# A change to a kernel

A Trainium2 kernel in raw Bass. Each change is traced through the code before it is run; then its result is given, and at the end why.

## The inputs

From the reference program:

~~~python
D_MODEL = 1024
BATCH = 1
SEQ = 1024
DEPTH = 2
DEC_BATCH = 8
DEC_SEQ = 4
PAST_LEN = 256
PAGE_SIZE = 128
N_A_LAYERS = DEPTH // 2
N_B_LAYERS = DEPTH - N_A_LAYERS
N_HEADS = 16
HEAD_DIM = D_MODEL // N_HEADS
CONV_WIDTH = 31
D_FF = 256 * math.ceil(8 * D_MODEL / (3 * 256))
Q_BLOCK = 128
LOGIT_BIAS_INIT = -6.0
RMS_EPS = 1e-6
LN_EPS = 1e-5
kernel_name = 'yoco_conformer_conv_stick_breaking_step'
_drawn_inputs = setup_inputs
def setup_inputs(seed: int = 0) -> dict:
    key = jax.random.key(seed)
    ks = jax.random.split(key, 32)
    f32 = jnp.float32
    n_pages = PAST_LEN // PAGE_SIZE
    n_used = DEC_BATCH * n_pages
    n_phys = n_used + max(1, n_used // 4)
    hd = N_HEADS * HEAD_DIM
    def nrm(k, shape, scale=1.0):
        return jax.random.normal(k, shape, f32) * scale
    page_table = jax.random.permutation(ks[5], n_phys)[:n_used].reshape(DEC_BATCH, n_pages).astype(jnp.int32)
    return {
        'x_prompt': nrm(ks[0], (BATCH, SEQ, D_MODEL)),
        'x_sample': nrm(ks[1], (DEC_BATCH, DEC_SEQ, D_MODEL)),
        'state_conv': nrm(ks[2], (N_A_LAYERS, DEC_BATCH, CONV_WIDTH - 1, D_MODEL), 0.5),
        'cache_k': nrm(ks[3], (n_phys, PAGE_SIZE, N_HEADS, HEAD_DIM)),
        'cache_v': nrm(ks[4], (n_phys, PAGE_SIZE, N_HEADS, HEAD_DIM)),
        'page_table': page_table,
        'norm_mix': 1.0 + nrm(ks[6], (DEPTH, D_MODEL), 0.02),
        'norm_ffn': 1.0 + nrm(ks[7], (DEPTH, D_MODEL), 0.02),
        'conv_w_pw1': nrm(ks[8], (N_A_LAYERS, D_MODEL, 2 * D_MODEL), D_MODEL ** -0.5),
        'conv_b_pw1': nrm(ks[9], (N_A_LAYERS, 2 * D_MODEL), 0.02),
        'conv_w_dw': nrm(ks[10], (N_A_LAYERS, CONV_WIDTH, D_MODEL), CONV_WIDTH ** -0.5),
        'conv_b_dw': nrm(ks[11], (N_A_LAYERS, D_MODEL), 0.02),
        'conv_ln_g': 1.0 + nrm(ks[12], (N_A_LAYERS, D_MODEL), 0.02),
        'conv_ln_b': nrm(ks[13], (N_A_LAYERS, D_MODEL), 0.02),
        'conv_w_pw2': nrm(ks[14], (N_A_LAYERS, D_MODEL, D_MODEL), D_MODEL ** -0.5),
        'conv_b_pw2': nrm(ks[15], (N_A_LAYERS, D_MODEL), 0.02),
        'kv_norm': 1.0 + nrm(ks[16], (D_MODEL,), 0.02),
        'w_kv': nrm(ks[17], (D_MODEL, 2 * hd), D_MODEL ** -0.5),
        'w_q': nrm(ks[18], (N_B_LAYERS, D_MODEL, hd), 0.5 * D_MODEL ** -0.5),
        'w_o': nrm(ks[19], (N_B_LAYERS, hd, D_MODEL), hd ** -0.5),
        'b_logit': LOGIT_BIAS_INIT + nrm(ks[24], (N_B_LAYERS, N_HEADS), 0.5),
        'ffn_w_gate': nrm(ks[20], (DEPTH, D_MODEL, D_FF), D_MODEL ** -0.5),
        'ffn_w_up': nrm(ks[21], (DEPTH, D_MODEL, D_FF), D_MODEL ** -0.5),
        'ffn_w_down': nrm(ks[22], (DEPTH, D_FF, D_MODEL), D_FF ** -0.5),
        'final_norm': 1.0 + nrm(ks[23], (D_MODEL,), 0.02),
    }
def setup_inputs(seed=0):
    import zlib
    import numpy as np
    out = dict(_drawn_inputs(seed))
    spreads = {}
    factors = {'cache_k': 3.433,
     'norm_ffn': 3.001,
     'conv_ln_g': 3.802,
     'conv_ln_b': 4.125,
     'kv_norm': 8.21,
     'w_q': 2.948,
     'final_norm': 8.446,
     'conv_b_pw2': 4.222}
    for name, (base, spread) in spreads.items():
        noise = np.random.default_rng([zlib.crc32(name.encode()), seed]).standard_normal(out[name].shape)
        drawn = base * np.exp(spread * noise) if base else spread * noise
        out[name] = __import__('jax').numpy.asarray(drawn.astype(out[name].dtype))
    for name, factor in factors.items():
        out[name] = (out[name] * factor).astype(out[name].dtype)
    return out
~~~

## The kernel

This version passes the check below. Parts that the changes do not touch are left out, as marked.

~~~python
from contextlib import ExitStack
import numpy as np
import concourse.bass as bass
from concourse import mybir
F32 = mybir.dt.float32
F32R = mybir.dt.float32r
I32 = mybir.dt.int32
ALU = mybir.AluOpType
ACT = mybir.ActivationFunctionType
ds = bass.ds
P = 128
D = 1024
KC = D // P
SEQ = 1024
NB, NQ = 8, 4
NS = NB * NQ
T = SEQ + NS
NTG = 3
TG = T // NTG
# ... lines 20 to 22 left out
H, DH = 16, 64
W = 31
# ... lines 25 to 37 left out
QT = 512
# ... lines 39 to 41 left out
NZ = 4
# ... lines 43 to 56 left out
U_FFN1 = U_O2 + 8
# ... lines 58 to 67 left out
REST_TILE = {3: 0, 5: 1, 1: 2, 4: 0, 6: 1, 7: 2}
SMALL_REST = {0: 0, 2: P + 1}
REST_FREE = {0: -2, 1: -7, 2: -2, 3: 0, 4: 1, 5: 4, 7: 4}
OUT_CHUNK = {NCHUNK + 3: 0, PAIR - 1: 1}
class Segment:
    def __init__(self, qb, low, n, off):
        self.qb, self.low, self.n = qb, low, n
        self.off = off
        self.cols = slice(off, off + n * P)
        self.first, self.last = low + n == qb + 1, low == 0
def chunk(g):
    off, out = 0, []
    for qb, low, n in HEAD_CHUNKS[g % NCHUNK]:
        out.append(Segment(qb, low, n, off))
        off += n * P
    assert off == QT
# ... lines 84 to 92 left out
OUT_JOBS = [(u, tg) for u in range(KC) for tg in range(2)] + [(u, 2) for u in range(KC)]
# ... lines 94 to 100 left out
def wait_alone(eng, semaphore, value):
    eng.wait_ge(semaphore, value)
    eng.sem_inc(PASSED[0], 1)
# ... lines 104 to 107 left out
def build(nc, x_t, params, wstream, conv_state, cache_kt, cache_v, page_table, bias_row, bias_dec,
          y_t, u_tail, us_tail, k_t, v_nat, k_scr, q_scr):
# ... lines 110 to 112 left out
    def sb(name, shape, dt=F32, stack=None):
        return (stack or ctx).enter_context(nc.sbuf_tensor(name, shape, dt))
# ... lines 115 to 118 left out
    w_raw = sb("w_raw", [P, RAW, KC * P])
    wh = sb("wh", [P, RING, KC * P], F32R)
    wl = sb("wl", [P, RING, KC * P], F32R)
    par = sb("par", [P, NPAR])
    eps = sb("eps", [P, 2])
# ... lines 124 to 130 stand in the diff
    sq = sb("sq", [P, 2, TG])
    lnv = sb("lnv", [P, TG])
    xg = sb("xg", [P, 3, TG])
    q_dec = sb("q_dec", [P, KC, NB, 2 * NQ])
    with ExitStack() as r:
        cv = sb("cv", [P, KC, T], F32, r)
        us = sb("us", [P, KC, NB, SLOT], F32, r)
        ub = sb("ub", [P, PAD + SEQ], F32, r)
    with ExitStack() as r:
        hh = sb("hh", [P, 4, T], F32R, r)
        hl = sb("hl", [P, 4, T], F32R, r)
        sg = sb("sg", [P, 2, TG], F32, r)
    with ExitStack() as r:
        stage = sb("stage", [P, 2, T], F32, r)
        stage_h = sb("stage_h", [P, 2, SEQ], F32R, r)
# ... lines 146 to 159 stand in the diff
    with ExitStack() as r:
        kp = sb("kp", [P, 4, KC, P], F32, r)
        vp = sb("vp", [P, 4, D], F32, r)
        kn = sb("kn", [P, KC, NS], F32, r)
# ... lines 164 to 173 stand in the diff
    def rest(seg, first, n):
        if seg.qb in SMALL_REST:
            tile, base = small_rest, SMALL_REST[seg.qb]
        else:
            tile, base = rest_tiles[REST_TILE[seg.qb]], SEQ - (seg.qb + 1) * P
        return tile[:, base + first:base + first + n]
# ... lines 180 to 183 left out
    banks = [ctx.enter_context(nc.psum_tensor(f"bank{i}", [P, 512], F32)) for i in range(8)]
    A, B, DN = banks[0:3], banks[3:6], banks[6:8]
    Z, TB = banks[0:NZ], banks[NZ:6]
# ... lines 187 to 204 left out
    consts = sem("consts")
    const_steps = sem("const_steps")
    class Norm:
        def __init__(self, name):
# ... lines 209 to 211 left out
            self.ln = sem(name + "_ln")
# ... lines 213 to 215 left out
            self.ready = sem(name + "_ready")
    n_mix0, n_ffn0, n_kv, n_ffn1, n_fin = (Norm(n) for n in ("mix0", "ffn0", "kv", "ffn1", "fin"))
    class Requant:
        def __init__(self, name):
            self.rstd = None
            self.xg, self.hi, self.ready = sem(name + "_xg"), sem(name + "_hi"), sem(name + "_ready")
    n_mix1 = Requant("mix1")
    class Glu:
        done = sem("glu_done")
        sig = sem("glu_sig")
# ... lines 226 to 237 left out
        ln = sem("ln_ln")
# ... lines 239 to 242 left out
        ready = sem("ln_ready")
    class Lin:
        done = sem("lin_done")
        out = sem("lin_out")
        def __init__(self, index):
            self.base = index * NTG * KC
    l_pw2, l_k, l_v, l_q, l_o = (Lin(i) for i in range(5))
# ... lines 250 to 253 left out
    q_stored = [sem("q_stored0"), sem("q_stored1")]
# ... lines 255 to 265 left out
        add = sem("ffn_add")
# ... lines 267 to 269 left out
    f0, f1 = Ffn(0), Ffn(1)
    class Att:
        k_in = [sem("k_in0"), sem("k_in1")]
# ... lines 273 to 279 left out
        sig = sem("z_sigmoid")
# ... lines 281 to 288 left out
    class Dec:
        k_in = [sem(f"kp_in{i}") for i in range(4)]
# ... lines 291 to 293 left out
        one = sem("dec_one")
# ... lines 295 to 298 left out
        ln = sem("dec_ln")
# ... lines 300 to 310 left out
    def _(sp):
        def load_unit(u):
            wait_alone(sp, w_split, u + 1)
            sp.dma_start(w_raw[:, u % RAW], wstream[u]).then_inc(w_in[u % RAW], 16)
        def load_units(first, last):
            with sp.Fori(0, (last - first) // 4) as it:
                for s in range(4):
                    u = it * 4 + (first + s)
                    wait_alone(sp, w_split, u + 1)
                    sp.dma_start(w_raw[:, (first + s) % RAW], wstream[ds(u, 1)].rearrange("a p n -> (a p) n"))\
                      .then_inc(w_in[(first + s) % RAW], 16)
        load_units(0, UNITS_ATT)
        for n in range(2):
            sp.wait_ge(k_stored[n], 5 * 16 * (KC // 2))
        for n in range(6):
            sp.wait_ge(v_stored[n], 16 * (3 * KC // 6))
# ... lines 327 to 333 stand in the diff
                      .then_inc(Att.q_in[e], 16)
            wait_count(sp, Att.av, used)
            sp.dma_start(v_sb[:, :, 2 * DH * e:2 * DH * e + DH],
                         v_nat[0:SEQ, h * DH:h * DH + DH].rearrange("(b p) d -> p b d", p=P))\
              .then_inc(Att.v_in[e], 16)
        sp.wait_ge(q_stored[0], 4 * 16)
        sp.dma_start(b_sb[:], bias_row).then_inc(Att.b_in, 16)
        load_head(0, 0)
        for n in range(2):
            sp.wait_ge(q_stored[n], 4 * 16 * (KC // 2))
# ... lines 344 to 349 left out
        sp.wait_ge(Att.o_lo, H)
        sp.dma_start(pages[:], page_table).then_inc(Dec.page_in, 16)
        sp.dma_start(kn[:], k_t[:, SEQ:T].rearrange("(c p) t -> p c t", p=P)).then_inc(Dec.new_in, 16)
        sp.dma_start(vnew[:], v_nat[SEQ:T, :]).then_inc(Dec.new_in, 16)
        sp.dma_start(b_dec[:], bias_dec).then_inc(Dec.new_in, 16)
        sp.wait_ge(Dec.page_in, 16)
        def load_page(n, ring, cache, done, landed):
            page = sp.value_load(pages[0:1, n:n + 1], min_val=0, max_val=cache_v.shape[0] - 1)
            sp.wait_ge(done, n + 1)
            sp.dma_start(ring[:, n % 4], cache(page)).then_inc(landed[n % 4], 16)
        def load_keys(n):
            load_page(n, kp, lambda page: cache_kt[ds(page, 1)].rearrange("a p c k -> (a p) c k"), Dec.kz, Dec.k_in)
# ... lines 362 to 368 left out
        for j, (u, tg) in enumerate(OUT_JOBS):
            if tg != 1 and unit < min(U_O + u + 5 + (8 if tg == 2 else 0), U_FFN1 + 2):
# ... lines 371 to 378 left out
        while unit < U_FFN1 + 2:
            load_unit(unit)
            unit += 1
        load_units(U_FFN1 + 2, UNITS)
    @block.gpsimd
    def _(pool):
        pool.sem_inc(w_split, RAW)
# ... lines 386 to 392 stand in the diff
        pool.affine_select(out=ident[:], in_=ident[:], compare_op=ALU.not_equal, fill=1.0, base=0,
                           pattern=[[-1, P]], channel_multiplier=1).then_inc(consts, 1)
        pool.affine_select(out=neg_tri[:], in_=neg_tri[:], compare_op=ALU.is_ge, fill=0.0, base=0,
                           pattern=[[-1, P]], channel_multiplier=1).then_inc(consts, 1)
        pool.memset(ub[:, 0:PAD], 0.0).then_inc(consts, 1)
# ... lines 398 to 420 left out
        def decode_conv(part, chunks):
            count = part * 2 * W
            shape = [P, chunks.stop - chunks.start, NB, NQ]
            acc = cv[:, chunks, SEQ:T].rearrange("p c (b q) -> p c b q", q=NQ)
            def per_chunk(cols):
                return cols.unsqueeze(2).unsqueeze(3).to_broadcast(shape)
            bias = per_chunk(par[:, off["b_dw"] + chunks.start:off["b_dw"] + chunks.stop])
            pool.wait_ge(Glu.out, 3 + NTG * chunks.stop)
            for k in range(W):
# ... lines 430 to 435 left out
                pool.tensor_tensor(acc, tap, bias if k == 0 else acc, ALU.add).then_inc(Glu.dec, 1)
# ... lines 437 to 441 left out
        pool.wait_ge(n_kv.ready, NTG * KC)
        pool.memset(mask_src, MASKED).then_inc(Att.mask_src, 1)
        pool.wait_ge(Att.mask_src, 1)
        pool.affine_select(out=mask_src, in_=mask_src, compare_op=ALU.is_ge, fill=0.0, base=0,
                           pattern=[[1, P]], channel_multiplier=-1).then_inc(Att.mask_src, 1)
        for n in range(2):
            pool.wait_ge(k_stored[n], 5 * 16 * (KC // 2))
        for n in range(6):
            pool.wait_ge(v_stored[n], 16 * (3 * KC // 6))
        pool.memset(v_sb[:, :, DH:2 * DH], 0.0).then_inc(Att.v_zero, 1)
        def att_weights(g):
# ... lines 453 to 465 stand in the diff
                    (0, [[-NQ, NB], [0, 2], [0, NQ]], 1),
                    (-1, [[NQ, NB], [0, 2], [1, NQ]], -1))):
                for c in range(KC):
                    if n:
                        pool.wait_ge(done, c + 1)
                    pool.affine_select(out=v[:, c], in_=v[:, c], compare_op=ALU.is_ge, fill=0.0, base=base,
# ... lines 472 to 479 left out
        for u in range(U_O + 7, U_FFN1 + 2):
            split_unit(u)
        split_units(U_FFN1 + 2, UNITS)
    @block.scalar
    def _(act):
# ... lines 485 to 491 left out
        act.sem_inc(Glu.saved[0], 16)
        act.sem_inc(Glu.saved[1], 16)
        act.sem_inc(Ffn.hi, 2)
# ... lines 495 to 497 left out
        def inv_rms(n, tg, bank):
            if tg:
                act.wait_ge(n.rstd, tg)
            act.wait_ge(n.ms, tg + 1)
            act.activation(lnv[:], bank[:, 0:TG], ACT.Ln, bias=eps[:, 0:1]).then_inc(n.ln, 1)
            act.wait_ge(n.ln, tg + 1)
            act.activation(rstd[:, tgs(tg)], lnv[:], ACT.Exp, scale=-0.5).then_inc(n.rstd, 1)
        def split_norm(n, tg):
            for c in range(KC):
                j = tg * KC + c
                act.wait_ge(n.xg, j + 1)
                act.activation(xh[:, c, tgs(tg)], xg[:, j % 3], ACT.Copy).then_inc(n.hi, 1)
# ... lines 510 to 514 left out
        act.wait_ge(consts, 7)
        act.activation(ident_r[:], ident[:], ACT.Copy).then_inc(consts, 1)
# ... lines 517 to 522 left out
        act.wait_ge(n_mix0.ready, NTG * KC)
        def conv_chunk(it, u):
# ... lines 525 to 527 left out
            for k in range(taps):
                mm = act.activation(diag(k), ident[:], ACT.Copy, scale=pcol("w_dw", c * W + (W - taps + k)))
            mm.then_inc(Glu.diag, 1)
            for tg in range(NTG):
# ... lines 532 to 534 left out
                act.activation(sq[:, tg % 2], B[tg][:, 0:TG], ACT.Sigmoid, bias=pcol("b_pw1", c + KC))\
                   .then_inc(Glu.sig, 1)
# ... lines 537 to 556 left out
        def ln_tail(tg):
# ... lines 558 to 561 left out
            act.activation(lnv[:], DN[tg % 2][:, 0:TG], ACT.Ln, bias=eps[:, 1:2]).then_inc(Glu.ln, 1)
            act.wait_ge(Glu.ln, tg + 1)
            act.activation(rstd[:, tgs(tg)], lnv[:], ACT.Exp, scale=-0.5).then_inc(Glu.rstd, 1)
            for c in range(KC):
                j = tg * KC + c
                act.wait_ge(Glu.y, j + 1)
                if j >= 3:
                    act.wait_ge(Glu.ready, j - 2)
# ... lines 570 to 579 left out
        def residual_squares(l, n):
            for j, (u, tg) in enumerate(FOUR_FIRST):
                act.wait_ge(l.out, l.base + j + 7)
# ... lines 583 to 585 left out
        def ffn(f, n_next):
            def tile(it, jj, cc, parity, tg):
                j = it * 6 + (f.hidden + jj)
                act.wait_ge(f.up, j + 1)
                act.wait_ge(f.mul, j + 2)
                act.activation(sg[:, jj % 2], A[jj % 3][:, 0:TG], ACT.Silu).then_inc(f.silu, 1)
                act.wait_ge(f.mul, j + 4)
                act.activation(hh[:, 2 * parity + cc, tgs(tg)], B[jj % 3][:, 0:TG], ACT.Copy).then_inc(f.hi, 1)
            def group(it, parity, jobs=GROUP_JOBS):
                for jj, (cc, tg) in enumerate(jobs):
                    tile(it, jj, cc, parity, tg)
            group(0, 0, FIRST_GROUP_JOBS)
            with act.Fori(0, NG // 2) as it:
                act.wait_ge(f.down, it * 48 + (f.outs + 1))
                group(it * 2 + 1, 1)
                act.wait_ge(f.down, it * 48 + (f.outs + 25))
                group(it * 2 + 2, 0)
            for tg in range(NTG):
                for c in range(KC):
                    j = tg * KC + c
                    act.wait_ge(f.add, f.outs + 2 + 24 * (NG - 1) + j + 1)
                    square(n_next, j, x[:, c, tgs(tg)])
# ... lines 608 to 612 left out
        def project_out(l, out, scr, stored, scale):
            base = 0 if l is l_k else NTG * KC
            per_chunk = (4 + (out is not None)) * 16
            def store(c):
                act.wait_ge(l.out, l.base + 6 + tiles_until(PAIR_FIRST, c))
                act.wait_ge(kq_lo, base + tiles_until(PAIR_FIRST, c))
                if out is not None:
# ... lines 620 to 624 left out
            for j, (c, tg) in enumerate(PAIR_FIRST):
                if c >= 2 and tg == 0:
                    act.wait_ge(stored[c % 2], per_chunk * (c // 2))
                    if out is None:
                        act.wait_ge(q_bd, 2 * (c - 1))
                n = TG if tg < NTG - 1 else PT2
                act.wait_ge(l.done, l.base + j + 1)
# ... lines 632 to 637 left out
        def store_values(c):
            for i in range(3):
                n = 3 * c + i
                act.wait_ge(v_copy, n + 3)
                if i < 2:
                    act.dma_start(v_nat[i * QT:(i + 1) * QT, c * P:(c + 1) * P].rearrange("(b p) d -> p b d", p=P),
                                  vn[:, n % 6].rearrange("p (b d) -> p b d", d=P)).then_inc(v_stored[n % 6], 16)
                else:
                    act.dma_start(v_nat[SEQ:T, c * P:(c + 1) * P], vn[0:NS, n % 6, 0:P])\
                       .then_inc(v_stored[n % 6], 16)
        project_out(l_k, k_t, k_scr, k_stored, 1.0)
        for j, (c, tg) in enumerate(PAIR_LAST):
            if tg == 0 and c < 2:
                act.wait_ge(k_stored[c], 5 * 16 * (KC // 2))
            elif tg == 0:
                act.wait_ge(v_turn, 3 * (c - 1))
            act.wait_ge(l_v.done, l_v.base + j + 1)
# ... lines 655 to 657 left out
        for tg in range(NTG):
            split_norm(n_mix1, tg)
        store_values(KC - 2)
        store_values(KC - 1)
        act.wait_ge(v_turn, 3 * KC)
        project_out(l_q, None, q_scr, q_stored, float(DH) ** -0.5)
        def att_sigmoids(g):
# ... lines 665 to 671 stand in the diff
            act.wait_ge(Att.turn, g + 1)
            wait_count(act, Att.av, g + 1 - AT_TILES)
            act.activation(at_sb[:, g % AT_TILES], TB[g % 2][:], ACT.Copy).then_inc(Att.at[0], 1)
        def att_out(g):
            it, qt = g // PAIR, OUT_CHUNK[g % PAIR]
            act.wait_ge(Att.av, g + 1)
            act.activation(xh[:, it, qt * QT:(qt + 1) * QT], DN[qt][:], ACT.Copy).then_inc(Att.o_hi, 1)
# ... lines 679 to 687 left out
        def dec_softplus():
            for n, (i, rows) in enumerate(((2, NS), (1, P), (0, P))):
# ... lines 690 to 692 left out
                act.activation(ds_sb[0:rows, i], ds_sb[0:rows, i], ACT.Ln, bias=1.0).then_inc(Dec.ln, 1)
        def dec_weights():
            for n, (i, rows) in enumerate(((2, NS), (1, P), (0, P))):
                act.wait_ge(Dec.cum, 3)
                act.activation(da_sb[0:rows, i], Z[i][0:rows, :], ACT.Exp).then_inc(Dec.a, 1)
        def dec_out():
            act.wait_ge(Dec.pv, 4 + 2 * NB + KC)
            for e in range(2):
                rows = slice(DH * e, DH * e + DH)
                act.activation(xh[rows, :, SEQ:T].rearrange("p c (b q) -> p c b q", q=NQ),
                               DN[0][rows, :].rearrange("p (c b e q) -> p c b e q", c=KC, b=NB, e=2)[:, :, :, e],
                               ACT.Copy).then_inc(Dec.o_hi, 1)
        for j, (u, tg) in enumerate(OUT_JOBS):
            act.wait_ge(l_o.out, l_o.base + j + 7)
            square(n_ffn1, j, x[:, u, tgs(tg)])
            if j == max(DEC_SCORES):
                dec_softplus()
            elif j == DEC_CUM - 1:
# ... lines 711 to 720 stand in the diff
        for tg in range(NTG):
            inv_rms(n_fin, tg, B[tg])
        for tg in range(NTG):
            for c in range(KC):
                act.wait_ge(n_fin.xg, tg * KC + c + 1)
# ... lines 726 to 728 left out
    def _(v):
        v.sem_inc(Glu.out, 3)
        v.sem_inc(Glu.conv, 2 * CONV_OPS)
        v.sem_inc(Lin.out, 6)
        v.sem_inc(v_copy, 2)
        v.sem_inc(Ffn.mul, 3)
        v.sem_inc(Ffn.add, 2)
        v.sem_inc(Ffn.lo, 3)
        def clear_ssq(n):
            v.memset(ssq[:], 0.0).then_inc(n.ssq, 2)
        def add_square(n, tg, jj, base=0):
            v.wait_ge(n.sq, base + (jj + 1))
            v.wait_ge(n.ssq, base + (jj + 2))
            v.tensor_tensor(ssq[:, tgs(tg)], ssq[:, tgs(tg)], sq[:, jj % 2], ALU.add).then_inc(n.ssq, 1)
        def normalise(n, g_name, tg):
            if n.rstd is not None:
                v.wait_ge(n.rstd, tg + 1)
            for c in range(KC + 1):
                j = tg * KC + c
                if c < KC:
                    if j >= 3:
                        v.wait_ge(n.ready, j - 2)
                    v.scalar_tensor_tensor(out=xg[:, j % 3], in0=x[:, c, tgs(tg)], scalar=pcol(g_name, c),
                                           in1=rstd[:, tgs(tg)], op0=ALU.mult, op1=ALU.mult).then_inc(n.xg, 1)
                if c:
                    v.wait_ge(n.hi, j)
                    v.tensor_tensor(xl[:, c - 1, tgs(tg)], xg[:, (j - 1) % 3],
                                    xh[:, c - 1, tgs(tg)].bitcast(F32), ALU.subtract).then_inc(n.ready, 1)
# ... lines 757 to 761 left out
        for tg in range(NTG):
            normalise(n_mix0, "g_mix0", tg)
        v.wait_ge(us_in, 16)
        v.wait_ge(consts, 7)
        v.memset(ssq[:, 0:PAD], 0.0).then_inc(ub_pad, 1)
        v.wait_ge(ub_pad, 1)
        def glu_rows(half, u):
            c = half * 2 + u
            for tg in range(NTG):
                v.wait_ge(Glu.sig, c * NTG + (tg + 1))
# ... lines 772 to 813 left out
        def ln_scale(tg):
            v.wait_ge(Glu.rstd, tg + 1)
            for c in range(KC + 1):
# ... lines 817 to 820 left out
                if c:
                    v.wait_ge(Glu.hi, j)
                    v.tensor_tensor(xl[:, c - 1, tgs(tg)], xg[:, (j - 1) % 3],
                                    xh[:, c - 1, tgs(tg)].bitcast(F32), ALU.subtract).then_inc(Glu.ready, 1)
# ... lines 825 to 830 left out
        def residual(l, n, bias):
            clear_ssq(n)
            for j, (u, tg) in enumerate(FOUR_FIRST):
                xt = x[:, u, tgs(tg)]
                v.wait_ge(l.done, l.base + j + 1)
# ... lines 836 to 847 left out
        def ffn(f, n_next):
            def group(it, parity, jobs=GROUP_JOBS):
                for jj, (cc, tg) in enumerate(jobs):
                    j = it * 6 + (f.hidden + jj)
                    hidden = B[jj % 3][:, 0:TG]
                    v.wait_ge(f.silu, j + 1)
                    v.tensor_tensor(hidden, hidden, sg[:, jj % 2], ALU.mult).then_inc(f.mul, 1)
                    v.wait_ge(f.hi, j + 3)
                    slot = 2 * parity + cc
                    v.tensor_tensor(hl[:, slot, tgs(tg)], hidden, hh[:, slot, tgs(tg)].bitcast(F32),
                                    ALU.subtract).then_inc(f.lo, 1)
            def down(it):
                for c in range(KC):
                    for tg in range(NTG):
                        n = c * NTG + tg
                        v.wait_ge(f.down, it * 24 + (f.outs + n + 2))
                        v.tensor_tensor(x[:, c, tgs(tg)], DN[n % 2][:, 0:TG], x[:, c, tgs(tg)], ALU.add)\
                         .then_inc(f.add, 1)
            group(0, 0, FIRST_GROUP_JOBS)
            with v.Fori(0, NG // 2) as it:
                group(it * 2 + 1, 1)
                down(it * 2)
                group(it * 2 + 2, 0)
                down(it * 2 + 1)
            clear_ssq(n_next)
            for tg in range(NTG):
                for c in range(KC):
                    j = tg * KC + c
                    v.wait_ge(f.down, f.outs + (NG - 1) * 24 + j + 2)
                    v.tensor_tensor(x[:, c, tgs(tg)], DN[j % 2][:, 0:TG], x[:, c, tgs(tg)], ALU.add)\
                     .then_inc(f.add, 1)
                    if j:
                        add_square(n_next, (j - 1) // KC, j - 1)
            add_square(n_next, NTG - 1, NTG * KC - 1)
        ffn(f0, n_kv)
        for tg in range(NTG):
            normalise(n_kv, "g_kv", tg)
        def stage_lo(l, c, tg):
            n = TG if tg < NTG - 1 else PT2
            v.wait_ge(l.out, l.base + 6 + tiles_until(PAIR_FIRST, c, tg))
            if c >= 2 and tg == 0:
                v.wait_ge(k_stored[c % 2] if l is l_k else q_stored[c % 2], (5 if l is l_k else 4) * 16 * (c // 2))
            cols = slice(tg * TG, tg * TG + n)
            v.tensor_tensor(stage_l[:, c % 2, cols], stage[:, c % 2, cols], stage_h[:, c % 2, cols].bitcast(F32),
# ... lines 892 to 894 left out
        def values(chunks):
            for n in range(3 * chunks.start, 3 * chunks.stop):
# ... lines 897 to 899 left out
                if n % 3 < 2:
                    v.tensor_copy(vn[:, n % 6, :], DN[n % 2][:, :]).then_inc(v_copy, 1)
                else:
                    v.tensor_copy(vn[0:NS, n % 6, 0:P], DN[n % 2][0:NS, 0:P]).then_inc(v_copy, 1)
        values(slice(0, KC - 2))
        for tg in range(NTG):
            v.wait_ge(l_v.done, l_v.base + tiles_until(PAIR_LAST, KC - 1, tg))
# ... lines 907 to 912 stand in the diff
                for e in range(2):
                    rows = slice(DH * e, DH * e + DH)
                    v.tensor_copy(q_dec[rows, c, :, NQ * e:NQ * e + NQ],
                                  stage[rows, c % 2, SEQ:T].rearrange("p (b q) -> p b q", q=NQ)).then_inc(q_bd, 1)
        def att_rest(g):
# ... lines 918 to 921 left out
            for seg in chunk(g):
                if not seg.first:
                    v.wait_ge(Att.rest, g)
                initial = 1.0 if seg.first else rest(seg, (seg.low + seg.n) * P, 1)
                ins = v.tensor_tensor_scan(rest(seg, seg.low * P, seg.n * P)[:, ::-1], Z[g % NZ][:, seg.cols][:, ::-1],
                                           zero[:].to_broadcast([P, seg.n * P]), initial, ALU.mult, ALU.add)
            ins.then_inc(Att.rest, 1)
        def att_evict(g):
            v.wait_ge(Att.turn, g + 1)
            wait_count(v, Att.av, g + 1 - AT_TILES)
            v.tensor_copy(at_sb[:, g % AT_TILES], TB[g % 2][:]).then_inc(Att.at[1], 1)
        def att_out(g):
            it, qt = g // PAIR, OUT_CHUNK[g % PAIR]
            cols = slice(qt * QT, (qt + 1) * QT)
# ... lines 936 to 950 stand in the diff
        for slot in range(-LEAD, NATT):
            if 0 <= slot + 1 < NATT and (slot + 1) % 2:
                att_evict(slot + 1)
            if 0 <= slot + LEAD - 1 < NATT:
                att_rest(slot + LEAD - 1)
            if slot >= 0 and slot % PAIR in OUT_CHUNK:
                att_out(slot)
        def dec_max():
            for n, (i, rows) in enumerate(((2, NS), (1, P), (0, P))):
                v.wait_ge(Dec.z, 1)
                v.tensor_scalar(ds_sb[0:rows, i], Z[i][0:rows, :], CLIP, None, ALU.min).then_inc(Dec.clip, 1)
            for n, (i, rows) in enumerate(((2, NS), (1, P), (0, P))):
                v.wait_ge(Dec.ln, n + 1)
                v.tensor_tensor(ds_sb[0:rows, i], Z[i][0:rows, :], ds_sb[0:rows, i], ALU.max).then_inc(Dec.s, 1)
        def dec_out():
            v.wait_ge(Dec.o_hi, 2)
            for e in range(2):
                rows = slice(DH * e, DH * e + DH)
                v.tensor_tensor(xl[rows, :, SEQ:T].rearrange("p c (b q) -> p c b q", q=NQ),
                                DN[0][rows, :].rearrange("p (c b e q) -> p c b e q", c=KC, b=NB, e=2)[:, :, :, e],
                                xh[rows, :, SEQ:T].bitcast(F32).rearrange("p c (b q) -> p c b q", q=NQ),
                                ALU.subtract).then_inc(Dec.o_lo, 1)
        v.wait_ge(Att.a, NATT)
        clear_ssq(n_ffn1)
        for j, (u, tg) in enumerate(OUT_JOBS):
            xt = x[:, u, tgs(tg)]
            v.wait_ge(l_o.done, l_o.base + j + 1)
            v.tensor_tensor(xt, banks[3 + j % 3][:, 0:TG], xt, ALU.add).then_inc(l_o.out, 1)
            add_square(n_ffn1, tg, j)
            if j == max(DEC_SCORES):
# ... lines 981 to 988 stand in the diff
            v.wait_ge(n_fin.rstd, tg + 1)
            for c in range(KC):
                v.scalar_tensor_tensor(out=x[:, c, tgs(tg)], in0=x[:, c, tgs(tg)], scalar=pcol("g_final", c),
                                       in1=rstd[:, tgs(tg)], op0=ALU.mult, op1=ALU.mult).then_inc(n_fin.xg, 1)
    @block.tensor
    def _(pe):
        pe.sem_inc(w_done, RING)
        pe.sem_inc(Glu.sqr, 2)
        pe.sem_inc(Glu.taps, 1)
        pe.sem_inc(Dec.kz, 4)
        pe.sem_inc(Dec.pv, 4)
        pe.sem_inc(Ffn.down, 1)
        def unit_ready(u):
            pe.wait_ge(w_split, u + (1 + RAW))
        def project(slot, tg, bank, done, release, ready=None, between=None):
            out = bank[:, 0:TG]
            first = True
            for k in range(KC):
                if ready is not None:
                    pe.wait_ge(ready[0], ready[1] + k + 1)
                w = slice(k * P, (k + 1) * P)
                for i, (a, b) in enumerate(((wh, xh), (wh, xl), (wl, xh))):
                    mm = pe.matmul(out, a[:, slot, w], b[:, k, tgs(tg)], start=(k == 0 and i == 0),
                                   stop=(k == KC - 1 and i == 2))
                    if first and release:
                        mm.then_inc(w_done, 1)
                    first = False
                if between is not None:
                    between(k)
            if done is not None:
                mm.then_inc(done, 1)
        def mean_square(n, tg, bank, count):
            pe.wait_ge(n.ssq, 2 + count)
            pe.matmul(bank[:, 0:TG], mean_w[:], ssq[:, tgs(tg)], start=True, stop=True).then_inc(n.ms, 1)
        def linear(l, first_unit, jobs, ready, after=None):
            for j, (u, tg) in enumerate(jobs):
                if tg == 0:
                    unit_ready(first_unit + u)
                pe.wait_ge(l.out, l.base + j + 1)
                release = j == 0 or jobs[j - 1] == (u - 1, NTG - 1)
                new_group = ready is not None and j == jobs.index((0, tg))
                project((first_unit + u) % RING, tg, banks[j % 6], l.done, release, (ready, tg * KC) if new_group else None)
                if after is not None:
                    after(j)
        pe.wait_ge(consts, 7)
        for tg in range(NTG):
            mean_square(n_mix0, tg, A[tg], (tg + 1) * KC)
        def conv_chunk(it, u):
            unit_ready(it * 4 + 2 * u)
            unit_ready(it * 4 + (2 * u + 1))
            for tg in range(NTG):
                pe.wait_ge(Glu.out, it * (2 * NTG) + (u * NTG + tg + 1))
                ready = (n_mix0.ready, tg * KC) if u == 0 else None
                project(2 * u, tg, A[tg], None, tg == 0, ready)
# ... lines 1043 to 1046 left out
            for h in range(2):
                for k in range(taps):
                    at = h * QT + W - taps + k
                    mm = pe.matmul(DN[h][:], diag(k), ubs[u][:, at:at + QT], start=(k == 0), stop=(k == taps - 1))
            mm.then_inc(Glu.taps, 1)
# ... lines 1052 to 1055 left out
        for c in range(KC):
# ... lines 1057 to 1059 left out
            for tg in range(NTG):
                mm = pe.matmul(A[tg][:, 0:TG], mean_w[:], cv[:, c, tgs(tg)], start=(c == 0), stop=(c == KC - 1))
                if c == KC - 1:
                    mm.then_inc(Glu.mean, 1)
        for tg in range(NTG):
            for c in range(KC):
                pe.wait_ge(Glu.sq, tg * KC + c + 1)
                if tg == 2 and c == 0:
                    pe.wait_ge(Glu.ln, 1)
                pe.matmul(DN[tg % 2][:, 0:TG], mean_w[:], sq[:, (tg * KC + c) % 2], start=(c == 0), stop=(c == KC - 1))\
                  .then_inc(Glu.sqr, 1)
        def residual_linear(l, first_unit, ready, n):
            if l is l_pw2:
                pe.wait_ge(Glu.cen, NTG * KC)
            linear(l, first_unit, FOUR_FIRST, ready)
            for tg in range(NTG):
                if tg == 2:
# ... lines 1077 to 1083 stand in the diff
                    if tg == 0:
                        unit_ready(unit + 2 * cc)
                        unit_ready(unit + (2 * cc + 1))
                    pe.wait_ge(f.lo, it * 6 + (f.hidden + jj + 1))
                    s = (first_slot[parity] + 2 * cc) % RING
# ... lines 1089 to 1094 stand in the diff
                for kk in range(2):
                    w = slice(((c % 4) * 2 + kk) * P, ((c % 4) * 2 + kk + 1) * P)
                    for i, (a, b) in enumerate(((wh, hh), (wh, hl), (wl, hh))):
                        mm = pe.matmul(DN[n % 2][:, 0:TG], a[:, s + c // 4, w], b[:, 2 * parity + kk, tgs(tg)],
                                       start=first, stop=(kk == 1 and i == 2))
                        if first and release:
                            mm.then_inc(w_done, 1)
                        first = False
                mm.then_inc(f.down, 1)
# ... lines 1104 to 1110 left out
            s0 = first_unit % RING
            first_slot = {0: s0}
            gate_up(0, first_unit, 0, n_in.ready)
            for it in range(NG // 2):
                base = it * 12 + (first_unit + 4)
                first_slot = {1: s0, 0: (s0 + 2) % RING}
                gate_up(it * 2 + 1, base, 1, None)
                down(it * 2, base + 4, s0, 0)
                gate_up(it * 2 + 2, base + 6, 0, None)
                down(it * 2 + 1, base + 10, (s0 + 2) % RING, 1)
            unit = first_unit + 3 * FC - 2
# ... lines 1122 to 1124 left out
            for tg in range(NTG):
# ... lines 1126 to 1128 left out
                if tg:
                    mean_square(n_next, tg - 1, B[tg - 1], tg * KC)
            mean_square(n_next, NTG - 1, B[NTG - 1], NTG * KC)
        ffn(f0, U_FFN0, n_ffn0, n_kv)
        linear(l_k, U_K, PAIR_FIRST, n_kv.ready)
        def turn(c):
            pe.wait_ge(l_v.out, l_v.base + 6 + tiles_until(PAIR_LAST, c))
            for i in range(3):
                n = 3 * c + i
                pe.wait_ge(v_copy, n + 1)
                for b in range(4 * i, min(4 * i + 4, 9)):
                    rows = min(P, T - b * P)
                    mm = pe.transpose(DN[n % 2][0:rows, (b % 4) * P:(b % 4 + 1) * P],
                                      stage[:, c % 2, b * P:b * P + rows], ident[:])
                mm.then_inc(v_turn, 1)
        linear(l_v, U_V, PAIR_LAST, None, lambda j: turn(j // NTG - 1) if j % NTG == 0 and 0 < j <= 3 * (KC - 2) else None)
        linear(l_q, U_Q, PAIR_FIRST, n_mix1.ready, lambda j: (turn(KC - 2), turn(KC - 1)) if j == 5 else None)
        def att_z(g):
            it, e, h = place(g)
            if g % NCHUNK == 0:
                pe.wait_ge(Att.k_in[e], it * 16 + 16)
# ... lines 1150 to 1156 stand in the diff
                if seg.first:
                    mm = pe.matmul(Z[g % NZ][:, seg.cols.stop - P:seg.cols.stop], ident_r[:], mask_r[:], start=False,
                                   stop=True, skip_group_check=True)
            mm.then_inc(Att.z, 1)
        def att_turn(g):
            pe.wait_ge(Att.a, g + 1)
# ... lines 1163 to 1169 stand in the diff
            if g % NCHUNK == 0:
                pe.wait_ge(Att.v_in[e], it * 16 + 16)
            if g % PAIR == 0:
                wait_count(pe, Att.o_lo, 2 * it - 1)
            elif g % PAIR == 2:
                wait_count(pe, Att.o_lo, 2 * it)
            pe.wait_ge(Att.at[g % 2], g // 2 + 1)
            for seg in chunk(g):
                out = DN[seg.qb // 4][:, seg.qb % 4 * P:(seg.qb % 4 + 1) * P]
                for b in range(seg.n):
                    mm = pe.matmul(out, v_sb[:, seg.low + b, DH * e:DH * e + P],
                                   at_sb[:, g % AT_TILES, seg.off + b * P:seg.off + (b + 1) * P],
                                   start=(g % PAIR in (0, 2) and b == 0),
                                   stop=(e == 1 and seg.last and b == seg.n - 1), skip_group_check=True)
            mm.then_inc(Att.av, 1)
        pe.wait_ge(consts, 8)
        pe.wait_ge(l_q.out, l_q.base + 6 + NTG * KC)
        pe.wait_ge(Att.v_zero, 1)
        pe.wait_ge(Att.const, 2)
        for slot in range(-LEAD, NATT):
            if 0 <= slot + 1 < NATT:
                att_turn(slot + 1)
            if slot + LEAD < NATT:
                att_z(slot + LEAD)
            if slot >= 0:
# ... lines 1195 to 1201 stand in the diff
            b, j = divmod(n, 2)
            if c == 0:
                pe.wait_ge(Dec.k_in[n % 4], 16 * (n // 4 + 1))
            cols = slice(c * NB * 8 + b * 8, c * NB * 8 + b * 8 + 8)
            mm = pe.matmul(Z[j][:, cols], kp[:, n % 4, c], q_dec[:, c, b], start=False, stop=True,
                           skip_group_check=True)
            if c == KC - 1:
                mm.then_inc(Dec.kz, 1)
        def dec_new_scores():
            for c in range(KC):
                mm = pe.matmul(Z[2][0:NS, c * 64:(c + 1) * 64], kn[:, c, :],
                               q_dec[:, c].rearrange("p b q -> p (b q)"), start=False, stop=True,
                               skip_group_check=True)
            mm.then_inc(Dec.z, 1)
        def dec_cum():
            pe.wait_ge(Dec.s, 3)
            pe.matmul(Z[1][:, :], neg_tri[:], ds_sb[:, 1], start=False, stop=True, skip_group_check=True)
            pe.matmul(Z[0][:, :], neg_tri[:], ds_sb[:, 0], start=False, stop=True, skip_group_check=True)
            pe.matmul(Z[0][:, :], neg_one[:], ds_sb[:, 1], start=False, stop=True, skip_group_check=True)
            pe.wait_ge(Dec.s_mask, 2 * KC)
            pe.matmul(Z[2][0:NS, :], neg_tri[0:NS, 0:NS], ds_sb[0:NS, 2], start=False, stop=True,
                      skip_group_check=True).then_inc(Dec.cum, 1)
            pe.matmul(Z[1][:, :], neg_one[0:NS, :], ds_sb[0:NS, 2], start=False, stop=True,
                      skip_group_check=True).then_inc(Dec.cum, 1)
            pe.matmul(Z[0][:, :], neg_one[0:NS, :], ds_sb[0:NS, 2], start=False, stop=True,
                      skip_group_check=True).then_inc(Dec.cum, 1)
        def dec_new_values():
            pe.wait_ge(Dec.a_mask, 2 * KC)
            for c in range(KC):
                pe.matmul(DN[0][:, c * 64:(c + 1) * 64], vnew[:, c * P:(c + 1) * P],
                          da_sb[0:NS, 2, c * 64:(c + 1) * 64], start=False, stop=True, skip_group_check=True)                  .then_inc(Dec.pv, 1)
        def dec_values(n, c):
# ... lines 1234 to 1238 left out
            cols = slice(c * NB * 8 + b * 8, c * NB * 8 + b * 8 + 8)
            mm = pe.matmul(DN[0][:, cols], vp[:, n % 4, c * P:(c + 1) * P], da_sb[:, j, cols],
                           start=(n == 0 and c == 0), stop=True, skip_group_check=True)
            if c == KC - 1:
                mm.then_inc(Dec.pv, 1)
# ... lines 1244 to 1250 left out
        for j, (u, tg) in enumerate(OUT_JOBS):
# ... lines 1252 to 1256 left out
            elif j == min(DEC_SCORES):
                dec_bias()
            elif j == max(DEC_SCORES) + 1:
                dec_new_scores()
            elif j == DEC_CUM:
# ... lines 1262 to 1275 stand in the diff
def _ffn_units(gate, up, down):
    gu = np.stack([_units(gate), _units(up)], axis=1).reshape(NG, 4, P, KC * P)
    dn = down.reshape(NG, 2, P, 2, 4, P).transpose(0, 3, 2, 4, 1, 5).reshape(NG, 2, P, KC * P)
    parts = [gu[0]]
    for g in range(1, NG):
# ... lines 1281 to 1284 left out
def kernel(x_prompt, x_sample, state_conv, cache_k, cache_v, page_table, norm_mix, norm_ffn, conv_w_pw1, conv_b_pw1,
# ... lines 1286 to 1308 left out
    ins = {
        "x_t": np.concatenate([x_prompt.reshape(SEQ, D), x_sample.reshape(NS, D)]).T,
# ... lines 1311 to 1317 left out
        "bias_dec": np.broadcast_to(b_logit[0].reshape(KC, 1, 2, 1), (KC, NB, 2, NQ)).reshape(1, QT),
# ... lines 1319 to 1336 left out
~~~

## The check

Each version is built for the chip and then run in the instruction-level simulator with its race detector on. The run must end, and the outputs must be finite and agree with the reference within bounds. A version can fail by a data race, a semaphore race, a deadlock, NaN or inf, wrong values, a read of memory that it has not written, or a refusal by the build. The simulator fills memory that was never written with NaN and refuses most reads of bytes that still belong to an earlier tile.

## Change 1, to the kernel above

~~~diff
--- before.py
+++ after.py
@@ -124,7 +124,7 @@
     mean_w = sb("mean_w", [P, P])
     ident = sb("ident", [P, P])
     neg_tri = sb("neg_tri", [P, P])
-    neg_one = sb("neg_one", [P, P])
+    mask_r = sb("mask_r", [P, P], F32R)
     ident_r = sb("ident_r", [P, P], F32R)
     rstd = sb("rstd", [P, T])
     ssq = sb("ssq", [P, T])
@@ -146,14 +146,15 @@
         stage_l = sb("stage_l", [P, 2, SEQ], F32R, r)
         vn = sb("vn", [P, 6, QT], F32, r)
     with ExitStack() as r:
-        s_sb = sb("s_sb", [P, NZ, QT], F32, r)
+        s_late = sb("s_late", [P, 2, QT], F32, r)
         at_sb = sb("at_sb", [P, AT_TILES, QT], F32, r)
+        k1_sb = sb("k1_sb", [P, SEQ], F32R, r)
         q1_sb = [sb("q1h_sb", [P, SEQ], F32R, r), sb("q1l_sb", [P, SEQ], F32R, r)]
-        mask_r = sb("mask_r", [P, P], F32R, r)
-        sb("gap", [P, 448], F32, r)
-        k_sb = sb("k_sb", [P, 2, SEQ], F32R, r)
+        sb("gap", [P, 576], F32, r)
+        k0_sb = sb("k0_sb", [P, SEQ], F32R, r)
         v_sb = sb("v_sb", [P, SEQ // P, 3 * DH], F32, r)
         q0_sb = [sb("q0h_sb", [P, SEQ], F32R, r), sb("q0l_sb", [P, SEQ], F32R, r)]
+        s_first = sb("s_first", [P, 2, QT], F32, r)
         b_sb = sb("b_sb", [P, H], F32, r)
         nb_sb = sb("nb_sb", [P, H], F32, r)
         zero = sb("zero", [P, 1], F32, r)
@@ -164,10 +165,12 @@
         vnew = sb("vnew", [NS, D], F32, r)
         b_dec = sb("b_dec", [1, QT], F32, r)
         one_row = sb("one_row", [1, P], F32, r)
+        neg_one = sb("neg_one", [P, P], F32, r)
         pages = sb("pages", [1, 2 * NB], I32, r)
         ds_sb = sb("ds_sb", [P, 3, QT], F32, r)
     da_sb = ds_sb
-    q_sb = [q0_sb, q1_sb]
+    q_sb, k_sb = [q0_sb, q1_sb], [k0_sb, k1_sb]
+    s_sb = [s_first[:, 0], s_first[:, 1], s_late[:, 0], s_late[:, 1]]
     rest_tiles = [ssq[:], xg[:].rearrange("p a t -> p (a t)"), rstd[:]]
     small_rest = sq[:].rearrange("p a t -> p (a t)")
     mask_src = small_rest[:, 2 * TG - P:2 * TG]
@@ -327,7 +330,7 @@
         def load_head(it, e):
             h, used = 2 * it + e, PAIR * (it - 1) + NCHUNK * (e + 1)
             wait_count(sp, Att.z, used)
-            sp.dma_start(k_sb[:, e].bitcast(F32), k_scr[h].rearrange("s d t -> (s d) t")).then_inc(Att.k_in[e], 16)
+            sp.dma_start(k_sb[e][:].bitcast(F32), k_scr[h].rearrange("s d t -> (s d) t")).then_inc(Att.k_in[e], 16)
             for part in range(2):
                 for half in range(2):
                     sp.dma_start(q_sb[e][part][DH * half:DH * half + DH, :].bitcast(F32), q_scr[h, part])\
@@ -386,7 +389,7 @@
         pool.memset(eps[:, 0:1], RMS_EPS).then_inc(consts, 1)
         pool.memset(eps[:, 1:2], LN_EPS).then_inc(consts, 1)
         pool.memset(mean_w[:], 1.0 / D).then_inc(consts, 1)
-        pool.memset(neg_one[:], -1.0).then_inc(consts, 1)
+        pool.sem_inc(consts, 1)
         pool.memset(ident[:], 0.0).then_inc(const_steps, 1)
         pool.memset(neg_tri[:], -1.0).then_inc(const_steps, 1)
         pool.wait_ge(const_steps, 2)
@@ -453,13 +456,14 @@
             pool.wait_ge(Att.sig, g + 1)
             pool.wait_ge(Att.rest, g + 1)
             for seg in chunk(g):
-                tile = s_sb[:, g % NZ, seg.cols]
+                tile = s_sb[g % NZ][:, seg.cols]
                 ins = pool.tensor_tensor(tile, rest(seg, seg.low * P + 1, seg.n * P), tile, ALU.mult)
             ins.then_inc(Att.a, 1)
         for g in range(NATT):
             att_weights(g)
         pool.wait_ge(Att.o_lo, H)
         pool.memset(one_row[:], 1.0).then_inc(Dec.one, 1)
+        pool.memset(neg_one[:], -1.0).then_inc(Dec.one, 1)
         def dec_mask(done, tile):
             v = tile.rearrange("p (c b e q) -> p c b e q", c=KC, b=NB, e=2)
             for n, (base, pat, mul) in enumerate((
@@ -665,7 +669,10 @@
             it, e, h = place(g)
             act.wait_ge(Att.z, g + 1)
             wait_count(act, Att.turn, g + 1 - NZ)
-            act.activation(s_sb[:, g % NZ], Z[g % NZ][:], ACT.Sigmoid, bias=b_sb[:, h:h + 1]).then_inc(Att.sig, 1)
+            if g == 2:
+                for n in range(2):
+                    act.wait_ge(q_stored[n], 4 * 16 * (KC // 2))
+            act.activation(s_sb[g % NZ], Z[g % NZ][:], ACT.Sigmoid, bias=b_sb[:, h:h + 1]).then_inc(Att.sig, 1)
             act.activation(Z[g % NZ][:], Z[g % NZ][:], ACT.Sigmoid, bias=nb_sb[:, h:h + 1], scale=-1.0)\
                .then_inc(Att.keep, 1)
         def att_evict(g):
@@ -711,10 +718,10 @@
                 dec_weights()
             elif j == max(DEC_VALUES):
                 dec_out()
-            elif j in (17, 20):
-                inv_rms(n_ffn1, (j - 17) // 3, DN[(j - 17) // 3])
-                split_norm(n_ffn1, (j - 17) // 3)
-        inv_rms(n_ffn1, 2, DN[0])
+            elif j in (16, 18):
+                inv_rms(n_ffn1, (j - 16) // 2, Z[(j - 16) // 2])
+                split_norm(n_ffn1, (j - 16) // 2)
+        inv_rms(n_ffn1, 2, DN[1])
         split_norm(n_ffn1, 2)
         ffn(f1, n_fin)
         table(LN_EXP_SET)
@@ -907,6 +914,11 @@
             normalise(n_mix1, "g_mix1", tg)
         values(slice(KC - 2, KC))
         v.wait_ge(q_zero, 1)
+        v.memset(zero[:], 0.0)
+        for tile in rest_tiles:
+            v.memset(tile[:, SEQ:SEQ + 1], 1.0)
+        for qb, base in SMALL_REST.items():
+            v.memset(small_rest[:, base + (qb + 1) * P:base + (qb + 1) * P + 1], 1.0)
         for c, tg in PAIR_FIRST:
             stage_lo(l_q, c, tg)
             if tg == NTG - 1:
@@ -936,15 +948,8 @@
             v.wait_ge(Att.o_hi, 2 * it + qt + 1)
             v.tensor_tensor(xl[:, it, cols], DN[qt][:], xh[:, it, cols].bitcast(F32), ALU.subtract)\
              .then_inc(Att.o_lo, 1)
-        for n in range(2):
-            v.wait_ge(q_stored[n], 4 * 16 * (KC // 2))
         v.wait_ge(Att.mask_src, 2)
         v.tensor_copy(mask_r[:], mask_src)
-        v.memset(zero[:], 0.0)
-        for tile in rest_tiles:
-            v.memset(tile[:, SEQ:SEQ + 1], 1.0)
-        for qb, base in SMALL_REST.items():
-            v.memset(small_rest[:, base + (qb + 1) * P:base + (qb + 1) * P + 1], 1.0)
         v.wait_ge(Att.b_in, 16)
         v.tensor_scalar(nb_sb[:], b_sb[:], -1.0, None, ALU.mult).then_inc(Att.const, 2)
         v.wait_ge(Att.const, 2)
@@ -981,8 +986,8 @@
                 dec_max()
             elif j == max(DEC_VALUES):
                 dec_out()
-            elif j in (17, 20):
-                normalise(n_ffn1, "g_ffn1", (j - 17) // 3)
+            elif j in (16, 18):
+                normalise(n_ffn1, "g_ffn1", (j - 16) // 2)
         normalise(n_ffn1, "g_ffn1", 2)
         ffn(f1, n_fin)
         for tg in range(NTG):
@@ -1077,7 +1082,7 @@
                     pe.wait_ge(n.ln, 1)
                 mean_square(n, tg, DN[tg % 2], (KC - 1) * NTG + tg + 1)
         residual_linear(l_pw2, U_PW2, Glu.ready, n_ffn0)
-        def ffn(f, first_unit, n_in, n_next):
+        def ffn(f, first_unit, n_in, n_next, late_norm=None):
             def gate_up(it, unit, parity, ready):
                 jobs = GROUP_JOBS if ready is None else FIRST_GROUP_JOBS
                 for jj, (cc, tg) in enumerate(jobs):
@@ -1089,6 +1094,8 @@
                     before_done = jj == 0 or (cc == 1 and jobs[jj - 1] == (0, NTG - 1))
                     project(s, tg, A[jj % 3], None, before_done, (ready, tg * KC) if cc == 0 and ready else None)
                     project(s + 1, tg, B[jj % 3], f.up, tg == NTG - 1)
+                    if ready is not None and jj == 1 and late_norm is not None:
+                        late_norm()
             def down_tile(s, parity, c, tg, n, it, release):
                 pe.wait_ge(f.add, it * 24 + (f.outs + n + 1))
                 first = True
@@ -1150,7 +1157,7 @@
                 pe.wait_ge(Att.q_in[e], it * 64 + 64)
             wait_count(pe, Att.rest, g + 1 - NZ)
             for seg in chunk(g):
-                out, keys = Z[g % NZ][:, seg.cols], k_sb[:, e, seg.low * P:(seg.low + seg.n) * P]
+                out, keys = Z[g % NZ][:, seg.cols], k_sb[e][:, seg.low * P:(seg.low + seg.n) * P]
                 queries = slice(seg.qb * P, (seg.qb + 1) * P)
                 pe.matmul(out, q_sb[e][0][:, queries], keys, start=True, stop=False)
                 mm = pe.matmul(out, q_sb[e][1][:, queries], keys, start=False, stop=True)
@@ -1163,7 +1170,7 @@
             wait_count(pe, Att.at[g % 2], g // 2)
             for b in range(QT // P):
                 cols = slice(b * P, (b + 1) * P)
-                mm = pe.transpose(TB[g % 2][:, cols], s_sb[:, g % NZ, cols], ident[:])
+                mm = pe.transpose(TB[g % 2][:, cols], s_sb[g % NZ][:, cols], ident[:])
             mm.then_inc(Att.turn, 1)
         def att_av(g):
             it, e, h = place(g)
@@ -1195,7 +1202,7 @@
                 att_av(slot)
         def dec_bias():
             pe.wait_ge(Dec.new_in, 48)
-            pe.wait_ge(Dec.one, 1)
+            pe.wait_ge(Dec.one, 2)
             for i, rows in ((0, P), (1, P), (2, NS)):
                 pe.matmul(Z[i][0:rows, :], one_row[0:1, 0:rows], b_dec[:], start=True, stop=True)
         def dec_scores(n, c):
@@ -1262,14 +1269,13 @@
                 dec_cum()
             elif j == max(DEC_VALUES) + 1:
                 dec_new_values()
+                mean_square(n_ffn1, 0, Z[0], 15)
+                mean_square(n_ffn1, 1, Z[1], 16)
                 pe.wait_ge(Dec.o_lo, 2)
-            elif j in (18, 21):
-                mean_square(n_ffn1, (j - 18) // 3, DN[(j - 18) // 3], (15, 16)[(j - 18) // 3])
             pe.wait_ge(l_o.out, l_o.base + j + 4)
             project(unit % RING, tg, banks[3 + j % 3], l_o.done, tg != 1, None, decode_between(j))
-        pe.wait_ge(n_ffn1.ln, 1)
-        mean_square(n_ffn1, 2, DN[0], len(OUT_JOBS))
-        ffn(f1, U_FFN1, n_ffn1, n_fin)
+        pe.wait_ge(n_ffn1.ln, 2)
+        ffn(f1, U_FFN1, n_ffn1, n_fin, lambda: mean_square(n_ffn1, 2, DN[1], len(OUT_JOBS)))
     ctx.close()
 def _units(w):
     return w.reshape(KC, P, -1, P).transpose(2, 1, 0, 3).reshape(-1, P, KC * P)
~~~

### Trace

1. Hunks in order.
- `neg_one` leaves the constants; `mask_r` takes its 512 bytes.
- `s_sb` splits into `s_first` and `s_late`, `k_sb` into `k0_sb` and `k1_sb`; the gap becomes 576 words.
- `neg_one` moves to the decode region.
- `load_head` uses `k_sb[e]`.
- A bare `pool.sem_inc(consts, 1)` replaces a memset.
- Pool fills `neg_one` after `Att.o_lo`.
- ACT waits `q_stored` at g == 2 only.
- The tg 0 and tg 1 ffn1 norms move to j in (16, 18), banks Z[0] and Z[1]; tg 2 goes to DN[1].
- Vector memsets of `zero` and the rest columns move earlier; its `q_stored` waits go.
- PE `ffn` gains `late_norm`, called after jj == 1.
- PE waits `Dec.one` 2.
- The mean squares of tg 0 and 1 move beside `dec_new_values`.
- After the out jobs PE waits `n_ffn1.ln` 2 and then enters `ffn`.

2. Layout of the attention region. AT_TILES is not printed. The old gap puts `k_sb` at 18688 + A, which with three tiles (6144) is 24832, exactly where `vn` starts (8448 + 8192 + 8192). On that basis the new offsets are: `s_late` 0, `at_sb` 4096, `k1` 10240, `q1` 14336, gap 22528, `k0` 24832, `v_sb` 28928, `q0` 35072, `s_first` 43264 to 47360. The old end was also 47360, so the peak does not grow. The decode region gains 512 bytes, to about 47168, still below it.

3. Does `q0` at 35072 hit the last `vn` slot, 35072 to 37120? SP waits `v_stored[n]` at 64 for all six before `load_head(0, 0)`, and Pool does so before zeroing `v_sb`. Every value store has then read its slot. `k1` and `q1` lie over `stage_h` and `stage_l`, and SP loads head 1 only after both `q_stored` reach 4 * 16 * 4.

4. Vector no longer waits `q_stored` before the `mask_r` copy. What can be written early? g = 0 and 1 go to `s_first`, beyond the staging region. `at_sb[0]` and `at_sb[1]` cover 4096 to 8192, inside `stage`, which the q path does not send to DRAM (`out` is None) as far as printed. Its Vector readers precede the `Att.const` increment on which PE waits. `at_sb[2]` overlaps `stage_h` and is first written at g = 2. That eviction needs `Att.turn` 3, hence sigmoid 2, which follows the ACT wait on `q_stored`. `s_late` is first written by that same sigmoid. `mask_r` used to sit in `stage_l`; now it is among the constants.

5. Moved memsets: `xg` column 1024 is in slot 2. `normalise(n_mix1)` ends with `v.wait_ge(n.hi, j)` at 24, so ACT has finished reading it. `rstd` was last read by Vector itself, and the same wait at 24 covers that read, since ACT waits `n.xg` 24 before its last `n.hi` increment. `ssq` was last read for `n_kv`, before its `rstd`. Columns 128 and 513 of `sq` are clear of `mask_src`, 576 to 704. `zero` lies past the staging region. Nothing conflicts.

6. `neg_one` in decode: offset 40448, over the low part of `q0`. Pool writes it after `Att.o_lo` 16, which is every attention output, so PE has stopped reading `q0`. `dec_bias` waits `Dec.one` 2, both increments, before `dec_cum` reads it. The `consts` total remains 7 from Pool, plus ACT's 1. `ds_sb` overlaps `s_first`, dead by then.

7. Mean squares in Z[0] and Z[1]: have ACT's exponentials read them? `dec_values` consumes `da_sb[:, 0]` and `[:, 1]`; its wait lines are left out, but that data comes from those reads. The waits are ssq 17 and 18, so jobs 14 and 15 must be evicted. That fits only if `max(DEC_VALUES) + 1` is 16; the value is not printed. With 16, ACT does square 15 before `dec_out` and Vector does add 15 before its own, so no cycle forms.

8. ACT at j = 16 writes `xh` tg 0 after `l_o.out` for job 16; remaining jobs read tg 2 only. j = 18 is the same for tg 1. PE's `wait_ge(n_ffn1.ln, 2)` covers ACT's reads of banks 0 and 1 before A[0] and A[1] are rewritten.

9. The removed block took a wait with it. Formerly `mean_square(n_ffn1, 2, DN[0], len(OUT_JOBS))` waited ssq 26 before `ffn`, and `add_square` 23 follows the eviction of job 23. So every output bank had been read by then. Now that wait is inside `late_norm`, after jj = 1. What protects banks 3 and 4 at jj = 0 and 1?

10. Last out jobs: bank `banks[3 + j % 3]`, so j = 21 is bank 3, j = 22 bank 4, j = 23 bank 5. PE waits `l_o.base + j + 4`; `Lin.out` starts 6 ahead, so at j = 23 the value 27 means jobs 0 to 20 are evicted. Jobs 21, 22 and 23 are not confirmed.

11. PE then waits `n_ffn1.ln` 2, an ACT increment in its j = 18 step. In `gate_up`, jj = 0: `unit_ready` concerns Pool's splits; `f.lo` at `f.hidden + 1` is satisfied by the head start of 3; `ready` for tg 0 is at most 8, reached in Vector's j = 16 step. A[0] is bank 0, then `project(s + 1, tg, B[0], f.up, ...)` writes bank 3 with `start=True`. None of these waits follows Vector's `v.tensor_tensor(xt, banks[3 + j % 3]...)` for job 21.

12. jj = 1 writes B[1], bank 4, while job 22 may be unread. Even if FIRST_GROUP_JOBS puts tg 1 there, `ready` 16 comes from Vector's j = 18 step, before jobs 21 and 22. jj = 2 on bank 5 is covered by the ssq 26 in `late_norm`. Lines 1104 to 1110 inside `ffn` are left out, but the printed loop and call show no wait on `l_o.out`. PE order says nothing of Vector completion: the engines are independent and, as the Trainium skill says under the PSUM buffer, an engine read and a TensorE write in one bank and quadrant must be semaphore-guarded.

13. DN[1]: attention is finished with it and decode uses DN[0]. The first down tile comes after `f.lo` increments that need ACT past its Ln of DN[1], so that bank is ordered.

14. Weighing: the layout and moved constants hold. A hang from an unseen `DEC_VALUES` is possible but unsupported. The unordered pair, Vector reading bank 3 for job 21 against PE writing B[0], exists in the printed order on every run. Forecast: a data race on PSUM banks 3 and 4 at entry to the second FFN.

Verdict before the run: it fails with a data race (chance of passing: 9 in 100).

### Result

The version failed with a data race.

~~~text
PsumBankConflict: PSUM bank conflict (core 0): PE WRITE(bank3) and the earlier DVE READ(bank3) both use PSUM bank 3, partitions 0-31, and nothing orders them: the earlier instruction is DVE instruction #1616 and engine PE is only synchronized with DVE instructions through #1614.
Prior Instruction I-7869 : DVE TensorTensor wait:S[lin_done]>=118 out=[dt.float32@x_set+5984:[[8448, 128], [1, 352]]] in=[dt.float32@bank3_set:[[512, 128], [1, 352]], dt.float32@x_set+5984:[[8448, 128], [1, 352]]] op=AluOpType.add  update:S[lin_out]++1
Current Instruction I-20998 :  PE Matmult out=[dt.float32@bank3_set:[[512, 128], [1, 352]]] in=[dt.float32r@xh_set:[[8448, 128], [1, 352]], dt.float32r@wh_set+3072:[[4096, 128], [1, 128]]] start_tensor_calc=True stop_tensor_calc=False tile_size=(128, 128) tile_position=(0, 0) 
~~~

## Trying a fix

Steps 9 to 11 found this fault. `S[lin_done]>=118` on the DVE read is 96 + 21 + 1, so it evicts job 21; PE's write to bank3 is B[0] at jj = 0. A repair needs `l_o.out` 96 + 6 + 24 = 126 before `ffn`, which also covers jobs 22 and 23.

~~~diff
--- before.py
+++ after.py
@@ -1275,4 +1275,5 @@
             pe.wait_ge(l_o.out, l_o.base + j + 4)
             project(unit % RING, tg, banks[3 + j % 3], l_o.done, tg != 1, None, decode_between(j))
+        pe.wait_ge(l_o.out, l_o.base + 6 + len(OUT_JOBS))
         pe.wait_ge(n_ffn1.ln, 2)
         ffn(f1, U_FFN1, n_ffn1, n_fin, lambda: mean_square(n_ffn1, 2, DN[1], len(OUT_JOBS)))
~~~

Vector raises `l_o.out` to 126 only with the eviction of job 23, so banks 3 to 5 are free before B[0] is written. No cycle forms: Vector reaches job 23 using the norms of tg 0 and 1, whose mean squares PE has already issued, and the tg 2 norm comes after the jobs. What remains is a later fault that the first one hid, perhaps at `late_norm` in DN[1]; the printed order there looks sound. Chance of passing: 88 in 100.

The patched version passed the check.

The patched version passed, so the wait closes the race without a hang; it was not run on a chip. It cures the fault with more order than needed. "A repair needs `l_o.out` 96 + 6 + 24 = 126" is too strict: 125 frees banks 3 and 4, and `late_norm` covers bank 5 before jj = 2. What is given up includes the overlap of jj = 0 and 1 with job 23's eviction, and that of the writes to A[0], bank 0, with the evictions of jobs 21 and 22, which A[0] does not need.

## Why change 1 failed

The deciding rule is in the Trainium skill's PSUM page: a TensorE write and a VectorE read of one bank and quadrant need a semaphore between them. In the passing kernel `mean_square(n_ffn1, 2, DN[0], len(OUT_JOBS))` stood before `ffn`, and its `ssq` wait of 26 followed every eviction. A chip would be harmed too if the accesses overlap, by a collision error and wrong reads, or if the write lands first, since Vector would then add the wrong values to `x` (not run).

The trace in hindsight. Steps 9 to 12 decided it, and they hold. Job 22 on bank 4 was not named by the message; the patched version's wait for base + 30 covers it. Step 2 rested on a guess of three `at_sb` tiles, and step 7 on the unprinted `DEC_VALUES`, where "fits only if" 16 was assumed. Steps 7 and 12 also leaned on left-out lines. The patched version keeps the layout, the moved constants and the early mean squares, so the simulator objects to none of them; the doubt about a hang closes there.

To carry over. When an instruction with its semaphore wait is moved later in its engine's queue, list every buffer that the wait also released and check that each write now ahead of it is still ordered after the last read by some other wait.
